# A change to a kernel

A Trainium2 kernel in raw Bass. Each change is traced through the code before it is run; then its result is given, and at the end why.

## The inputs

From the reference program:

~~~python
D_MODEL = 1024
BATCH = 1
SEQ = 128
DEPTH = 1
DEC_BATCH = 1
DEC_SEQ = 512
PAST_LEN = 256
GRID_W = 64
MIX_WIDTH = D_MODEL
ATTN_WIDTH = MIX_WIDTH // 2
N_HEADS = 8
HEAD_DIM = ATTN_WIDTH // N_HEADS
SGU_WIDTH = MIX_WIDTH - ATTN_WIDTH
SGU_GROUPS = 4
SGU_GROUP_DIM = SGU_WIDTH // SGU_GROUPS
CHUNK = 128
WIN_H_MAX = 8
WIN_W = 16
Q_BLOCK = 128
IN_WIDTH = 3 * ATTN_WIDTH + 2 * SGU_WIDTH
N_EXPERTS = 16
N_EXPERT_GROUPS = 4
EXPERTS_PER_GROUP = N_EXPERTS // N_EXPERT_GROUPS
TOP_K = 2
D_EXPERT = 256
EPS = 1e-6
NEG = -1e30
kernel_name = "hybrid_natten_sgu_moe_diffusion_step"
_drawn_inputs = setup_inputs
def setup_inputs(seed: int = 0) -> dict:
    key = jax.random.key(seed)
    ks = jax.random.split(key, 26)
    f32 = jnp.float32
    def nrm(k, shape, scale):
        return jax.random.normal(k, shape, f32) * scale
    D = D_MODEL
    kv_shape = (DEC_BATCH, DEPTH, PAST_LEN, N_HEADS, HEAD_DIM)
    return {
        "x_prompt": nrm(ks[0], (BATCH, SEQ, D), 1.0),
        "x_sample": nrm(ks[1], (DEC_BATCH, DEC_SEQ, D), 1.0),
        "cache_k": nrm(ks[2], kv_shape, 1.0),
        "cache_v": nrm(ks[3], kv_shape, 1.0),
        "c": nrm(ks[4], (DEC_BATCH, D), 1.0),
        "c_ctx": nrm(ks[5], (D,), 1.0),
        "w_ada": nrm(ks[6], (DEPTH, D, 6 * D), 0.5 * D ** -0.5),
        "b_ada": nrm(ks[7], (DEPTH, 6 * D), 0.02),
        "norm1_w": 1.0 + nrm(ks[8], (DEPTH, D), 0.02),
        "norm2_w": 1.0 + nrm(ks[9], (DEPTH, D), 0.02),
        "w_in": nrm(ks[10], (DEPTH, D, IN_WIDTH), D ** -0.5),
        "q_norm_w": 1.0 + nrm(ks[11], (DEPTH, HEAD_DIM), 0.02),
        "k_norm_w": 1.0 + nrm(ks[12], (DEPTH, HEAD_DIM), 0.02),
        "rpb": nrm(ks[13], (DEPTH, N_HEADS, 2 * WIN_H_MAX - 1, 2 * WIN_W - 1), 0.1),
        "w_sgu": nrm(ks[14], (DEPTH, SGU_GROUPS, CHUNK, CHUNK), CHUNK ** -0.5),
        "b_sgu": 1.0 + nrm(ks[15], (DEPTH, SGU_GROUPS, CHUNK), 0.1),
        "sgu_ln_w": 1.0 + nrm(ks[16], (DEPTH, SGU_GROUPS, SGU_GROUP_DIM), 0.02),
        "sgu_ln_b": nrm(ks[17], (DEPTH, SGU_GROUPS, SGU_GROUP_DIM), 0.02),
        "w_out": nrm(ks[18], (DEPTH, MIX_WIDTH, D), MIX_WIDTH ** -0.5),
        "w_router": nrm(ks[19], (D, N_EXPERTS), D ** -0.5),
        "b_router": nrm(ks[20], (N_EXPERTS,), 0.01),
        "w1": nrm(ks[21], (DEPTH, N_EXPERTS, D, D_EXPERT), D ** -0.5),
        "w3": nrm(ks[22], (DEPTH, N_EXPERTS, D, D_EXPERT), D ** -0.5),
        "w2": nrm(ks[23], (DEPTH, N_EXPERTS, D_EXPERT, D), D_EXPERT ** -0.5),
    }
def setup_inputs(seed=0):
    import zlib
    import numpy as np
    out = dict(_drawn_inputs(seed))
    spreads = {}
    factors = {'cache_k': 2.786,
     'norm1_w': 3.099,
     'q_norm_w': 29.331,
     'k_norm_w': 9.838,
     'rpb': 26.789,
     'sgu_ln_w': 22.547,
     'sgu_ln_b': 23.019,
     'norm2_w': 8.0,
     'b_sgu': 4.397,
     'b_router': 5.76}
    for name, (base, spread) in spreads.items():
        noise = np.random.default_rng([zlib.crc32(name.encode()), seed]).standard_normal(out[name].shape)
        drawn = base * np.exp(spread * noise) if base else spread * noise
        out[name] = __import__('jax').numpy.asarray(drawn.astype(out[name].dtype))
    for name, factor in factors.items():
        out[name] = (out[name] * factor).astype(out[name].dtype)
    return out
~~~

## The kernel

This version passes the check below. Parts that the changes do not touch are left out, as marked.

~~~python
from contextlib import ExitStack
import concourse.bass as bass
from concourse import mybir
F32 = mybir.dt.float32
F32R = mybir.dt.float32r
BF16 = mybir.dt.bfloat16
F16 = mybir.dt.float16
U32 = mybir.dt.uint32
I32 = mybir.dt.int32
ALU = mybir.AluOpType
ACT = mybir.ActivationFunctionType
X = mybir.AxisListType.X
P = 128
D = 1024
KD = D // P
# ... lines 16 to 19 left out
TILES = 5
TOK = TILES * P
CTX, LAT = 0, 1
# ... lines 23 to 31 left out
MAX_BLOCKS = EXPERTS + 10
SHARED = EXPERTS // 2 - 1
POOL_TILES = 3
NEG = -1e30
EPS = 1e-6
# ... lines 37 to 43 stand in the diff
     k_norm_w, rpb_runs, w_sgu_t, b_sgu, ln_w, ln_b, w_out, w_router, b_router, w1, w3, w2) = t_in
    y_prompt, y_sample, new_k, new_v = t_out
    ctx = ExitStack()
    with ctx:
        def sb(name, shape, dt=F32):
            return ctx.enter_context(nc.sbuf_tensor(name, shape, dt))
        def sb_both(name, n):
            with nc.sbuf_tensor(name, [P, n], F32) as plain:
                pass
            return plain, sb(name + "_r", [P, n], F32R)
        def sem(name):
            return ctx.enter_context(nc.semaphore(name))
        ada_rows = nc.dram_tensor("ada_rows", (6, 2, D), F32, kind="Internal").ap()
# ... lines 57 to 63 stand in the diff
        hT_hi = cat_r
        w13_raw = [big[:, v * 2 * D:(v + 1) * 2 * D] for v in range(2)]
        w13_hi = [big_r[:, a:a + CHUNK].rearrange("p (v n) -> p v n", v=2) for a in (3 * CHUNK, 2 * CHUNK)]
        w13_lo = [big_r[:, a:a + CHUNK].rearrange("p (v n) -> p v n", v=2) for a in (CHUNK, 4 * CHUNK)]
        y_in = [[big[:, (2 * t + j) * D:(2 * t + j + 1) * D] for j in range(2)] for t in range(TILES)]
        y_fin = [big[:, (2 * TILES + t) * D:(2 * TILES + t + 1) * D] for t in range(TILES)]
        hu, hu_r = sb_both("hu", KD * TOK + GROUPS * TOK)
        hT = hu[:, 0:KD * TOK].rearrange("p (k n) -> p k n", k=KD)
        w2_hi = [hu_r[:, s * 2 * D:(s + 1) * 2 * D] for s in range(2)]
        hT_lo = hu_r[:, 0:KD * TOK].rearrange("p (k n) -> p k n", k=KD)
        uT = hu[:, KD * TOK:].rearrange("p (g n) -> p g n", g=GROUPS)
# ... lines 75 to 83 left out
        qT = qk[:, 0:4 * TOK].rearrange("p (k n) -> p k n", k=4)
        kT = qk[:, 4 * TOK:8 * TOK].rearrange("p (k n) -> p k n", k=4)
# ... lines 86 to 102 left out
        hgT_hi, hgT_lo = [[a.rearrange("p (k n) -> p k n", k=KD) for a in ab] for ab in (
            (po_r[:, 0:D], hu_r[:, 6 * D:7 * D]), (po_r[:, D:2 * D], big_r[:, 5 * CHUNK:5 * CHUNK + D]))]
# ... lines 105 to 111 left out
        ada_s = sb("ada_s", [P, D])
        masks = {m: ada_s[:, i * P:(i + 1) * P] for i, m in enumerate(("left", "right", "from", "upto", "both"))}
        x1_part = [xt[:, D + s * 512:D + (s + 1) * 512] for s in range(2)]
        def sg_hi(j, t):
            if j < 3:
                return rs_r[:, j * TOK + t * P:j * TOK + (t + 1) * P]
            return rs_r[:, 3 * TOK:3 * TOK + P] if t == 0 else hu_r[:, 56 * P + (t - 1) * P:56 * P + t * P]
# ... lines 119 to 124 left out
        ident = sb("ident", [P, P])
        ones = sb("ones", [P, P])
        before = sb("before", [P, P], BF16)
# ... lines 128 to 131 left out
        def cut(n, shape=None, dt=F32):
# ... lines 133 to 135 left out
            return a if shape is None else a.rearrange(shape[0], **shape[1])
        cond = cut(16, ("p (c k) -> p c k", dict(c=2)))
        fold = cut(2)
        bcol = cut(16, ("p (v k) -> p v k", dict(v=2)))
        n1w = cut(8)
        colB = cut(16, ("p (k c) -> p k c", dict(c=2)))
        colA = cut(16, ("p (k c) -> p k c", dict(c=2)))
# ... lines 143 to 160 left out
            a = norms[:, r_at[0]:r_at[0] + n]
            r_at[0] += n
            return a
        banks = [ctx.enter_context(nc.psum_tensor(f"bank{i}", [P, 512], F32)) for i in range(8)]
        y_banks = ((banks[0], banks[1]), (banks[2], banks[7]))
# ... lines 166 to 172 stand in the diff
        ones_ready, n2_in, consts_ready, rstd_ready, norm_rstd_ready, n_rstd2 = [sem(n) for n in (
            "ones_ready", "n2_in", "consts_ready", "rstd_ready", "norm_rstd_ready", "n_rstd2")]
        silu_ready, ada_done, ada_copied, col_done, cols_ready = [sem(n) for n in (
            "silu_ready", "ada_done", "ada_copied", "col_done", "cols_ready")]
        ss_ready, ms_ready, xn_ready, xT_done, xT_act, xT_dve = [sem(n) for n in (
            "ss_ready", "ms_ready", "xn_ready", "xT_done", "xT_act", "xT_dve")]
        hi_free, hT_hi_ready, hT_val, hT_pool, hT_lo_ready, win_hi, win_lo, wout_hi, wout_lo = [sem(n) for n in (
            "hi_free", "hT_hi_ready", "hT_val", "hT_pool", "hT_lo_ready", "win_hi", "win_lo", "wout_hi", "wout_lo")]
        sg_hi_ready, sg_lo_ready, aT_lo_ready = [sem(n) for n in ("sg_hi_ready", "sg_lo_ready", "aT_lo_ready")]
        proj_done, proj_out, raw_ready, raw_normed, nT_done, nT_copied, normed_ms = [sem(n) for n in (
            "proj_done", "proj_out", "raw_ready", "raw_normed", "nT_done", "nT_copied", "normed_ms")]
        new_out, sgu_done, sgu_out, row_in, row_out = [sem(n) for n in (
            "new_out", "sgu_done", "sgu_out", "row_in", "row_out")]
        bm_ready, scored, win_ready, nmax_ready, exp_done, pT_done, pT_dve, pT_act = [sem(n) for n in (
            "bm_ready", "scored", "win_ready", "nmax_ready", "exp_done", "pT_done", "pT_dve", "pT_act")]
        pv_done, o_ready, aT_done, aT_copied = [sem(n) for n in ("pv_done", "o_ready", "aT_done", "aT_copied")]
        x_again, g1_in, bc_in, wout_done, x1_ready, ss2_ready, ms2_ready, h2_ready, h2_stored = [sem(n) for n in (
            "x_again", "g1_in", "bc_in", "wout_done", "x1_ready", "ss2_ready", "ms2_ready", "h2_ready", "h2_stored")]
        h2_out = [sem(f"h2_out{s}") for s in range(2)]
        h2T_done, h2T_act, h2T_dve, z_done, s_ready, m_ready, ranks_done, hot_ready, inv_done, table_ready = [
            sem(n) for n in ("h2T_done", "h2T_act", "h2T_dve", "z_done", "s_ready", "m_ready", "ranks_done",
                             "hot_ready", "inv_done", "table_ready")]
        hot_b_ready, gates_ready = sem("hot_b_ready"), sem("gates_ready")
        w13_in = [sem(f"w{1 + 2 * v}_in") for v in range(2)]
        w2_in = [sem(f"w2_in{s}") for s in range(2)]
        hg_in = [sem(f"hg_in{s}") for s in range(2)]
        hgT_done, hgT_hi_ready, hgT_lo_ready, w13_done, silu_done, hid_ready, hidT_done = [sem(n) for n in (
            "hgT_done", "hgT_hi_ready", "hgT_lo_ready", "w13_done", "silu_done", "hid_ready", "hidT_done")]
        hidT_hi_ready, hidT_lo_ready, w13_hi_ready, w13_lo_ready, w2_hi_ready, w2_lo_ready = [sem(n) for n in (
            "hidT_hi_ready", "hidT_lo_ready", "w13_hi_ready", "w13_lo_ready", "w2_hi_ready", "w2_lo_ready")]
        y_done, y_act, y_stored, idx_ready = [sem(n) for n in ("y_done", "y_act", "y_stored", "idx_ready")]
        back_in = [sem(f"back_in{t}") for t in range(TILES)]
# ... lines 205 to 212 stand in the diff
        slot_of = {key: slot for key, slot, _ in chunks}
        hi_slot = {key: hi for key, _, hi in chunks}
        nth_of = {key: sum(s == slot for _, s, _ in chunks[:n + 1]) for n, (key, slot, _) in enumerate(chunks)}
        def user_before(key, slot):
            for other, s, hi in reversed(chunks[:[c[0] for c in chunks].index(key)]):
                if slot in (s, hi):
                    return other
            return None
        ada_v = w_ada.rearrange("(p k) n -> p k n", k=KD)
        in_v = w_in.rearrange("(p k) n -> p k n", k=KD)
# ... lines 223 to 239 stand in the diff
            return ap[..., P + t - 1:TOK:4]
        steps = [(t, h) for t in range(TILES) for h in range(HEADS)]
        ada_first = (2, 20)
        ada_at = {first + k: (g, k) for g, first in enumerate(ada_first) for k in range(KD)}
        ada_ends = {first + KD - 1: g for g, first in enumerate(ada_first)}
# ... lines 245 to 250 left out
        def used(key):
            kind, j = key
            if kind == "ada":
                return (ada1_done, j + 1) if j < 4 else (ada_done, j // 4)
            if kind == "in":
                return proj_done, max(n for n, p in enumerate(proj) if p[0] == j) + 1
# ... lines 257 to 281 left out
        def _(sp):
            def store_rows(g):
                sp.wait_ge(rows_ready, g + 1)
                for q in range(4):
                    v, half = 2 + 2 * g + q // 2, q % 2
                    sp.dma_start(ada_rows[v, :, half * 512:(half + 1) * 512],
                                 ada_s[32 * q:32 * q + 2, g * 512:(g + 1) * 512]).then_inc(row_out, 16)
            for t in range(TILES):
                sp.dma_start(x_sb[:, t, :], tile_rows(x_prompt, x_sample, t)).then_inc(x_in[t], 16)
            for key, slot, _ in chunks:
                kind, j = key
                if (kind, j) == ("ada", 4):
                    sp.wait_ge(zero_ready, 1)
                    fill = slot_out[EXPERTS * P:].rearrange("(p b) (v n) -> p (b v) n", p=P, n=256)
                    sp.dma_start(fill, zero[:].unsqueeze(1).to_broadcast((P, fill.shape[1], 256))).then_inc(
# ... lines 297 to 303 left out
                src = {"ada": ada_v, "in": in_v, "out": out_v}[kind]
                sp.dma_start(ring[slot], src[:, :, 512 * j:512 * (j + 1)]).then_inc(ring_in[slot], 16)
# ... lines 306 to 353 left out
        def _(pool):
# ... lines 355 to 360 left out
            nc.gpsimd.memset(ones[:], 1.0).then_inc(ones_ready, 1)
# ... lines 362 to 366 left out
            nc.gpsimd.affine_select(out=ident[:], in_=ones[:], pattern=[[-1, P]], compare_op=ALU.is_equal,
                                    fill=0.0, base=0, channel_multiplier=1).then_inc(consts_ready, 1)
            nc.gpsimd.affine_select(out=before[:], in_=ones_b[:], pattern=[[1, P]], compare_op=ALU.is_gt,
                                    fill=0.0, base=0, channel_multiplier=-1).then_inc(consts_ready, 1)
            pool.wait_ge(consts_ready, 3)
            for t in range(TILES):
# ... lines 373 to 378 stand in the diff
            pool.dma_start(lnb, ln_b.partition_broadcast(P)).then_inc(norms_in, 16)
            pool.dma_start(bsg, b_sgu.partition_broadcast(P)).then_inc(norms_in, 16)
            pool.dma_start(wsT, w_sgu_t).then_inc(norms_in, 16)
            pool.dma_start(ckT, cache_kt).then_inc(cache_in, 16)
# ... lines 383 to 395 stand in the diff
                    out=masks[name], in_=src, pattern=[[side * GRID_H, COLS], [0, GRID_H]],
# ... lines 397 to 403 stand in the diff
            mask("upto", 0, -1, zero[:, 0:P])
            mask("both", 0, -1, masks["from"])
            for i, n in enumerate(rows):
                w = 4 if proj[n][1] == "gv" else HEADS
# ... lines 408 to 424 left out
            for piece, rel, name in (
                    (LEFT_EDGE, 0, "from"), (LEFT_EDGE + 1, 1, "right"), (INNER, -1, "left"), (INNER + 1, 0, "both"),
                    (INNER + 2, 1, "right"), (RIGHT_EDGE, -1, "left"), (RIGHT_EDGE + 1, 0, "upto")):
                for odd in range(2):
                    keys = bass.AP(slab.tensor, slab.offset + COLS * (rel + 1) + odd * RPB_W,
                                   [slab.ap[0], slab.ap[1], (1, COLS), (2 * RPB_W, GRID_H // 2)])
                    nc.gpsimd.tensor_tensor(
                        bm[:, :, piece, :].rearrange("p h (c a b) -> p h c a b", a=2, c=COLS)[:, :, :, odd], keys,
                        masks[name].rearrange("p (c a b) -> p c a b", a=2, c=COLS)[:, :, odd].unsqueeze(1).to_broadcast(
# ... lines 434 to 437 left out
            for cnd in range(2):
                pool.dma_start(g1b[:, cnd, :], ada_rows[2, cnd].partition_broadcast(P)).then_inc(g1_in, 16)
# ... lines 440 to 442 left out
            for cnd in range(2):
                for v in range(3):
                    pool.dma_start(bc[:, v, cnd, :], ada_rows[3 + v, cnd].partition_broadcast(P)).then_inc(bc_in, 16)
            for out, step, base, per_row in ((desc, -1, EXPERTS, 0), (iota_b, 1, 0, 0), (iota_p, 1, 0, 0),
                                             (first_slot, P, 0, 0), (next_blk, -P, P * (EXPERTS - 1), 0),
                                             (tokid, P, 0, 1)):
                nc.gpsimd.iota(out, pattern=[[step, out.shape[1]]], base=base, channel_multiplier=per_row,
# ... lines 450 to 454 left out
            nc.gpsimd.tensor_tensor(hot_bt.rearrange("p (t b) -> p t b", t=TILES),
                                    hot_b.rearrange("p (t b) -> p t b", t=TILES),
                                    tokid.unsqueeze(2).to_broadcast((P, TILES, 56)), ALU.mult).then_inc(hot_b_ready, 1)
# ... lines 458 to 461 left out
            def hold(i):
                nc.gpsimd.tensor_tensor(held[:, i:i + 1], mhalf[:, 0:1], mhalf[:, 0:1], ALU.mult)
# ... lines 464 to 488 left out
        def _(act):
            with nc.allow_non_contiguous_dma(reason="columns of the conditioning"):
# ... lines 491 to 497 left out
            def copy_xT(t):
                act.wait_ge(xT_done, t + 1)
                nc.scalar.activation(hT[:, 0:4, t * P:(t + 1) * P], banks[2 * (t % 3)][:].rearrange(
                    "p (k n) -> p k n", n=P), ACT.Copy).then_inc(xT_act, 1)
# ... lines 502 to 508 left out
            def split_hi(key, piece, ready):
                if piece == 0:
                    act.wait_ge(ring_in[slot_of[key]], 16 * nth_of[key])
                    last = user_before(key, hi_slot[key])
                    if last:
                        act.wait_ge(*used(last))
                ks = slice(2 * piece, 2 * piece + 2)
                nc.scalar.activation(ring_r[hi_slot[key]][:, ks, :], ring[slot_of[key]][:, ks, :],
                                     ACT.Copy).then_inc(ready, 1)
            for piece in range(4):
# ... lines 519 to 530 stand in the diff
                    act.wait_ge(raw_normed, i - 1)
                    if proj[rows[i - 2]][1] in ("q", "k"):
                        act.wait_ge(nT_done, i - 1)
                    if proj[rows[i - 2]] == (1, "k", 0):
                        act.wait_ge(new_out, 16)
# ... lines 536 to 542 left out
                else:
                    g, w = t
                    lo, hi = w * TOK // 2, (w + 1) * TOK // 2
                    nc.scalar.activation(uT[:, g, lo:hi], out[:, 0:hi - lo], ACT.Gelu_apprx_tanh).then_inc(proj_out, 1)
                for i, piece in split_at.get(n, ()):
                    split_hi(("in", in_order[i]), piece, win_hi)
# ... lines 549 to 554 left out
            def softmax(n):
                t, h = steps[n]
                bank = 2 * (n % 2)
# ... lines 558 to 564 left out
                if t:
# ... lines 566 to 568 left out
                    src = banks[bank + 1][:, 0:CACHE]
                else:
                    src = banks[bank + 1][:, 0:P]
# ... lines 572 to 585 left out
            def round_sg(j):
# ... lines 587 to 589 left out
                if j < 3:
                    nc.scalar.activation(rs_r[:, j * TOK:(j + 1) * TOK], row, ACT.Copy).then_inc(sg_hi_ready, 1)
# ... lines 592 to 594 left out
            for n in range(len(steps) + 2):
# ... lines 596 to 601 left out
                if 36 <= n < 40:
                    split_hi(("out", 0), n - 36, wout_hi)
                if n >= 2 and steps[n - 2][1] == HEADS - 1:
                    copy_aT(steps[n - 2][0])
            for piece in range(4):
                split_hi(("out", 1), piece, wout_hi)
# ... lines 608 to 630 left out
            def hgT_rounded(b, p):
# ... lines 632 to 634 left out
                for half in range(2):
                    nc.scalar.activation(hgT_hi[p][:, 4 * half:4 * half + 4, :], banks[4 + half][:].rearrange(
# ... lines 637 to 698 left out
        def _(dve):
# ... lines 700 to 705 left out
            def copy_xT(t):
                dve.wait_ge(xT_done, t + 1)
                V.tensor_copy(hT[:, 4:8, t * P:(t + 1) * P], banks[2 * (t % 3) + 1][:].rearrange(
                    "p (k n) -> p k n", n=P)).then_inc(xT_dve, 1)
            dve.wait_ge(consts_ready, 3)
            V.tensor_reduce(fold, ident[:, :].rearrange("p (q c) -> p c q", c=32)[:, 0:2, :], X,
                            ALU.add).then_inc(fold_ready, 1)
            for t in range(TILES):
                dve.wait_ge(ss_ready, t + 1)
                V.tensor_scalar(xms[:, t:t + 1], xss[:, t:t + 1], 1.0 / D, EPS, ALU.mult, ALU.add).then_inc(ms_ready, 1)
                dve.wait_ge(rstd_ready, t + 1)
                V.tensor_scalar(x_sb[:, t, :], x_sb[:, t, :], xr[:, t:t + 1], None, ALU.mult).then_inc(xn_ready, 1)
# ... lines 718 to 721 left out
            def split_lo(key, piece, made, ready):
                dve.wait_ge(*made)
                ks = slice(2 * piece, 2 * piece + 2)
                slot = slot_of[key]
                V.tensor_tensor(ring_r[slot][:, ks, :], ring[slot][:, ks, :],
                                ring_r[hi_slot[key]][:, ks, :].bitcast(F32), ALU.subtract).then_inc(ready, 1)
            for piece in range(4):
                split_lo(("in", 0), piece, (win_hi, piece + 1), win_lo)
            dve.wait_ge(small_in, 32)
# ... lines 731 to 740 stand in the diff
                    V.tensor_tensor(colB, col, b, ALU.add).then_inc(cols_ready, 1)
                else:
                    link(V.tensor_tensor(colA, col, b, ALU.add))
                    link(V.tensor_scalar(colA, colA, 1.0, None, ALU.add))
                    V.tensor_tensor(colA, colA, n1w.unsqueeze(2).to_broadcast((P, KD, 2)), ALU.mult).then_inc(cols_ready, 1)
# ... lines 746 to 768 stand in the diff
                n = rows[i]
                kind = proj[n][1]
                r = raw[i % 2]
                dve.wait_ge(proj_out, n + 1)
                if kind == "gv":
# ... lines 774 to 776 left out
                    link(V.tensor_scalar(mean, mean, -1.0 / P, None, ALU.mult))
                    link(V.tensor_tensor(g, g, mean.unsqueeze(2).to_broadcast((P, GROUPS, P)), ALU.add))
                    link(V.tensor_tensor(s, g, g, ALU.mult))
                    link(V.tensor_reduce(ssq[i % 2][:, 0:4], s, X, ALU.add))
                    V.tensor_scalar(msq[i % 2][:, 0:4], ssq[i % 2][:, 0:4], 1.0 / P, EPS, ALU.mult,
                                    ALU.add).then_inc(normed_ms, 1)
                else:
                    dve.wait_ge(raw_ready, i + 1)
                    link(V.tensor_reduce(ssq[i % 2], sq[i % 2].rearrange("p (h d) -> p h d", h=HEADS), X, ALU.add))
                    V.tensor_scalar(msq[i % 2], ssq[i % 2], 1.0 / HD, EPS, ALU.mult, ALU.add).then_inc(normed_ms, 1)
            def norm_tail(i):
                n = rows[i]
                _, kind, t = proj[n]
# ... lines 790 to 793 left out
                link(V.tensor_tensor(rv, rv, rsq[i % 2][:, 0:g].unsqueeze(2).to_broadcast((P, g, 512 // g)), ALU.mult))
                if kind == "gv":
                    link(V.tensor_tensor(r, r, lnw, ALU.mult))
                    V.tensor_tensor(vv[:, t, :], r, lnb, ALU.add).then_inc(raw_normed, 1)
                else:
                    V.tensor_tensor(rv, rv, (qw if kind == "q" else kw).unsqueeze(1).to_broadcast((P, HEADS, HD)),
                                    ALU.mult).then_inc(raw_normed, 1)
            def copy_nT(i):
                _, kind, t = proj[rows[i]]
                dve.wait_ge(nT_done, i + 1)
                V.tensor_copy((qT if kind == "q" else kT)[:, :, t * P:(t + 1) * P],
                              banks[4 + i % 2][:].rearrange("p (j n) -> p j n", n=P)).then_inc(nT_copied, 1)
            def split_next(n):
                for i, piece in split_at.get(n, ()):
                    split_lo(("in", in_order[i]), piece, (win_hi, 4 * i + piece + 1), win_lo)
            for n, (_, kind, t) in enumerate(proj):
                if n in row_no:
# ... lines 811 to 819 stand in the diff
                s = sq[t % 2].rearrange("p (g n) -> p g n", g=GROUPS)
                link(V.tensor_tensor(s, banks[4 + t % 2][:].rearrange("p (g n) -> p g n", g=GROUPS),
                                     bsg.rearrange("p (g n) -> p g n", g=GROUPS), ALU.add))
                V.tensor_tensor(positions(catT[:, 4:8, :], t), s, positions(uT, t), ALU.mult).then_inc(sgu_out, 1)
            def rest_sg(j):
                dve.wait_ge(sg_hi_ready, j + 1)
                if j < 3:
                    V.tensor_tensor(cat_r[:, 4 + j, :], catT[:, 4 + j, :], rs_r[:, j * TOK:(j + 1) * TOK].bitcast(F32),
                                    ALU.subtract).then_inc(sg_lo_ready, 1)
                else:
                    V.tensor_tensor(cat_r[:, 7, 0:P], catT[:, 7, 0:P], sg_hi(3, 0).bitcast(F32),
                                    ALU.subtract).then_inc(sg_lo_ready, 1)
                    V.tensor_tensor(cat_r[:, 7, P:], catT[:, 7, P:], hu_r[:, 56 * P:60 * P].bitcast(F32),
                                    ALU.subtract).then_inc(sg_lo_ready, 1)
            def rest_aT(t):
# ... lines 835 to 837 left out
                ts = slice(t * P, (t + 1) * P)
                V.tensor_tensor(att_lo[:, :, ts], banks[4][:].rearrange("p (j n) -> p j n", n=P),
                                cat_r[:, 0:4, ts].bitcast(F32), ALU.subtract).then_inc(aT_lo_ready, 1)
            def ada_group(g):
# ... lines 842 to 844 left out
                out = ada_s[:, g * 512:(g + 1) * 512]
# ... lines 846 to 850 left out
                V.scalar_tensor_tensor(out[0:64], out[0:64], 1.0, n2_q[0:64], ALU.add,
                                       ALU.mult).then_inc(rows_ready, 1)
            def largest(n):
                t, h = steps[n]
                bank = 2 * (n % 2)
                p = n % 2
                dve.wait_ge(scored, n + 1)
                if t == 0:
                    link(V.tensor_reduce(m_ctx[:, p:p + 1], banks[bank + 1][:, 0:P], X, ALU.max))
                    V.tensor_scalar(nmax[:, p:p + 1], m_ctx[:, p:p + 1], -1.0, None, ALU.mult).then_inc(nmax_ready, 1)
                    return
                _, nt, piece = span(t)
                dve.wait_ge(bias_ready, {1: 4, 4: 14}.get(t, 10))
                V.tensor_tensor_reduce(out=win[p][:, 0:nt * P], in0=banks[bank][:, 0:nt * P],
                                       in1=bm[:, h, piece:piece + nt, :].rearrange("p v n -> p (v n)"),
                                       scale=1.0, scalar=-3e38, op0=ALU.add, op1=ALU.max,
                                       accum_out=m_win[:, p:p + 1]).then_inc(win_ready, 1)
                link(V.tensor_reduce(m_ctx[:, p:p + 1], banks[bank + 1][:, 0:CACHE], X, ALU.max))
                dve.wait_ge(win_ready, n - HEADS + 1)
                V.tensor_scalar(nmax[:, p:p + 1], m_ctx[:, p:p + 1], m_win[:, p:p + 1], -1.0, ALU.max,
                                ALU.mult).then_inc(nmax_ready, 1)
# ... lines 872 to 880 left out
            def normalise(t):
# ... lines 882 to 891 left out
                V.tensor_tensor(o_row.rearrange("p (h d) -> p h d", h=HEADS),
                                banks[6][:].rearrange("p (h d) -> p h d", h=HEADS),
                                rsum.unsqueeze(2).to_broadcast((P, HEADS, HD)), ALU.mult).then_inc(o_ready, 1)
            for n in range(len(steps) + 2):
# ... lines 896 to 906 left out
                if 37 <= n < 41:
                    split_lo(("out", 0), n - 37, (wout_hi, n - 36), wout_lo)
            for piece in range(4):
                split_lo(("out", 1), piece, (wout_hi, 5 + piece), wout_lo)
            dve.wait_ge(g1_in, 32)
            dve.wait_ge(new_out, 32)
            def second_norm(t):
                cnd = LAT if t else CTX
                dve.wait_ge(ss2_ready, t + 1)
                V.tensor_scalar(xms[:, t:t + 1], xss[:, t:t + 1], 1.0 / D, EPS, ALU.mult, ALU.add).then_inc(ms2_ready, 1)
# ... lines 917 to 920 left out
                link(V.scalar_tensor_tensor(h2[t % 2], x_sb[:, t, :], xr[:, t:t + 1], bc[:, 1, cnd, :],
                                            ALU.mult, ALU.mult))
                V.tensor_tensor(h2[t % 2], h2[t % 2], bc[:, 0, cnd, :], ALU.add).then_inc(h2_ready, 1)
# ... lines 924 to 928 left out
            for n in range(2 * TILES):
                half, t = n // TILES, n % TILES
                cnd = LAT if t else CTX
# ... lines 932 to 990 left out
            V.tensor_tensor(hot_b.rearrange("p (s b) -> p s b", s=10), wide(blk_u, 10, 28),
                            iota_b.unsqueeze(1).to_broadcast((P, 10, 28)), ALU.is_equal).then_inc(hot_b_ready, 1)
            link(V.tensor_scalar(place_u, slot_u, P - 1, None, ALU.bitwise_and))
            for half in range(2):
                ss = slice(5 * half, 5 * half + 5)
                V.tensor_tensor(hot_s.rearrange("p (s n) -> p s n", s=10)[:, ss], wide(place_u[:, ss], 5, P),
                                iota_p.unsqueeze(1).to_broadcast((P, 5, P)), ALU.is_equal).then_inc(hot_ready, 1)
# ... lines 998 to 1002 left out
            link(V.tensor_tensor(cmp_e[:, 0:5], iota_b[:, 0:10].rearrange("p (i k) -> p i k", k=2)[:, :, 0],
                                 bend[:, 15:16].to_broadcast((P, 5)), ALU.is_lt))
# ... lines 1005 to 1009 left out
            for j, hot in enumerate((hot1, hot2)):
                link(V.tensor_tensor(tmp, scores_s, hot, ALU.mult))
# ... lines 1012 to 1014 left out
            link(V.tensor_tensor(gates, gate_s.rearrange("p (k t) -> p k t", k=2),
                                 t5b.unsqueeze(1).to_broadcast((P, 2, TILES)), ALU.mult))
            V.engine_nop().then_inc(gates_ready, 1)
            def w13_rest(b, v, p):
                dve.wait_ge(w13_hi_ready, 2 * b + v + 1)
                V.tensor_tensor(w13_lo[p][:, v, :], w13_raw[v], w13_hi[p][:, v, :].bitcast(F32),
                                ALU.subtract).then_inc(w13_lo_ready, 1)
            def w2_rest(b, p):
                dve.wait_ge(w2_hi_ready, b + 1)
                V.tensor_tensor(w2_lo[p][:, :], w2_raw[p][:, :], w2_hi[p].bitcast(F32),
                                ALU.subtract).then_inc(w2_lo_ready, 1)
            def hgT_rest(b, p):
                for half in range(2):
                    dve.wait_ge(hgT_hi_ready, 2 * b + half + 1)
                    ks = slice(4 * half, 4 * half + 4)
                    V.tensor_tensor(hgT_lo[p][:, ks, :], banks[4 + half][:].rearrange("p (j n) -> p j n", n=P),
                                    hgT_hi[p][:, ks, :].bitcast(F32), ALU.subtract).then_inc(hgT_lo_ready, 1)
            def hidT_rest(b):
                dve.wait_ge(hidT_hi_ready, b + 1)
                V.tensor_tensor(hidT_lo, banks[3][:, 0:2 * P].rearrange("p (j n) -> p j n", n=P),
                                hidT_hi.bitcast(F32), ALU.subtract).then_inc(hidT_lo_ready, 1)
            def hidden(b, p):
                dve.wait_ge(silu_done, b + 1)
                V.tensor_tensor(hid[p], banks[6][:, DE:2 * DE], sil, ALU.mult).then_inc(hid_ready, 1)
# ... lines 1039 to 1064 left out
            for t in range(TILES):
# ... lines 1066 to 1068 left out
                link(V.scalar_tensor_tensor(f, y_in[t][1], gates[:, 1, t:t + 1], f, ALU.mult, ALU.add))
                V.tensor_tensor(f, f, bc[:, 2, LAT if t else CTX, :], ALU.mult).then_inc(fin_moe, 1)
# ... lines 1071 to 1074 left out
        def _(pe):
            T = nc.tensor
            def arrived(key):
                slot = slot_of[key]
                pe.wait_ge(ring_in[slot], 16 * nth_of[key])
                return ring[slot]
            def three(out, lhs, rhs, start, stop):
                T.matmul(out, lhs[0], rhs[0], start=start, stop=False)
                T.matmul(out, lhs[0], rhs[1], start=False, stop=False)
                return T.matmul(out, lhs[1], rhs[0], start=False, stop=stop)
            def ada(j):
                w = arrived(("ada", j))
                if j >= 2:
                    pe.wait_ge(ada_copied, j - 1)
                for k in range(KD):
                    q = k % 4
                    ins = T.matmul(banks[6 + j % 2][32 * q:32 * (q + 1), :], silT[:, k, :], w[:, k, :],
                                   start=(k < 4), stop=(k >= 4))
                ins.then_inc(ada1_done, 1)
            pe.wait_ge(consts_ready, 3)
            pe.wait_ge(ones_ready, 4)
            for t in range(TILES):
                pe.wait_ge(xn_ready, t + 1)
                if t >= 3:
                    pe.wait_ge(xT_act, t - 2)
                    pe.wait_ge(xT_dve, t - 2)
                xrow = x_sb[:, t, :].rearrange("p (c k) -> p k c", k=KD)
                for k in range(KD):
                    ins = T.transpose(banks[2 * (t % 3) + k // 4][:, (k % 4) * P:(k % 4 + 1) * P], xrow[:, k, :],
                                      ident[:])
# ... lines 1105 to 1120 stand in the diff
                    pe.wait_ge(nT_copied, i - 1)
# ... lines 1122 to 1140 stand in the diff
                        ins = three(bank[:, 0:TOK // 2], [w[:, k, g * P:(g + 1) * P] for w in (w_hi, w_lo)],
                                    [h[:, k, ts] for h in (hT_hi, hT_lo)], k == 0, k == KD - 1)
                    else:
                        if kind == "gv" and t:
                            lhs = [positions(h[:, k, :], t) for h in (hT_hi, hT_lo)]
                        else:
# ... lines 1147 to 1154 stand in the diff
            for t in range(TILES):
                if t >= 2:
                    pe.wait_ge(sgu_out, t - 1)
                for g in range(GROUPS):
                    ins = T.matmul(banks[4 + t % 2][:, g * P:(g + 1) * P], vv[:, t, g * P:(g + 1) * P],
                                   wsT[:, g * P:(g + 1) * P], start=True, stop=True)
                ins.then_inc(sgu_done, 1)
            def ada_part(g, k):
                if k == 0 and g:
                    pe.wait_ge(rows_ready, g)
                for q in range(4):
                    w = arrived(("ada", 4 + 4 * g + q))
                    ins = T.matmul(banks[7][32 * q:32 * (q + 1), :], silT[:, k, :], w[:, k, :], start=(k == 0),
# ... lines 1168 to 1170 left out
            def scores(n):
                t, h = steps[n]
                hp, lo = h // 2, HD * (h % 2)
                bank = 2 * (n % 2)
# ... lines 1175 to 1177 left out
                if t == 0:
                    T.matmul(banks[bank + 1][:, 0:P], q, kT[lo:lo + HD, hp, 0:P], start=True,
# ... lines 1180 to 1182 left out
                T.matmul(banks[bank][:, 0:nt * P], q, kT[lo:lo + HD, hp, (1 + first) * P:(1 + first + nt) * P],
                         start=True, stop=True)
                T.matmul(banks[bank + 1][:, 0:CACHE], q, ckT[lo:lo + HD, hp, :], start=True,
                         stop=True).then_inc(scored, 1)
            def prob_T(n):
# ... lines 1188 to 1198 left out
                for j in range(key_tiles(t)):
                    bank, at_ = (4, j) if j < 3 else (5, j - 3)
                    ins = T.transpose(banks[bank][:, at_ * P:(at_ + 1) * P], probs[n % 2][:, j * P:(j + 1) * P], ident[:])
# ... lines 1202 to 1204 left out
            def values(n):
# ... lines 1206 to 1213 left out
                for j in range(nk):
# ... lines 1215 to 1220 left out
                    ins = T.matmul(banks[6][:, lo:lo + HD], pT[n % 2][:, j, :], v, start=(j == 0),
                                   stop=(j == nk - 1))
                ins.then_inc(pv_done, 1)
            def att_T(t):
                pe.wait_ge(o_ready, t + 1)
                for j in range(4):
                    ins = T.transpose(banks[4][:, j * P:(j + 1) * P], o_row[:, j * P:(j + 1) * P], ident[:])
# ... lines 1228 to 1244 left out
            def router(t):
# ... lines 1246 to 1250 left out
                for k in range(KD):
                    ins = T.transpose(banks[4 + k // 4][:, (k % 4) * P:(k % 4 + 1) * P], hrow[:, k, :], ident[:])
# ... lines 1253 to 1255 left out
                for k in range(KD):
                    ins = T.matmul(banks[6][:, t * EXPERTS:(t + 1) * EXPERTS], h2T[:, k, :], wr_sb[:, k, :],
                                   start=(k == 0), stop=(k == KD - 1))
                ins.then_inc(z_done, 1)
            for n in range(2 * TILES):
                half, t = n // TILES, n % TILES
                key = ("out", half)
                w_hi, w_lo = ring_r[hi_slot[key]], ring_r[slot_of[key]]
                if n >= 4:
                    pe.wait_ge(x1_ready, n - 3)
                ts = slice(t * P, (t + 1) * P)
                for k in range(KD):
                    if t == 0 and k % 2 == 0:
                        pe.wait_ge(wout_lo, 4 * half + k // 2 + 1)
# ... lines 1270 to 1357 left out
def kernel(x_prompt, x_sample, cache_k, cache_v, c, c_ctx, w_ada, b_ada, norm1_w, norm2_w, w_in, q_norm_w, k_norm_w,
# ... lines 1359 to 1385 left out
    ins = [nc.dram_tensor(n, arrays[n].shape, mybir.dt.from_np(arrays[n].dtype), kind="ExternalInput").ap()
           for n in _INS]
# ... lines 1388 to 1391 left out
    def in_order(x):
# ... lines 1393 to 1395 left out
~~~

## The check

Each version is built for the chip and then run in the instruction-level simulator with its race detector on. The run must end, and the outputs must be finite and agree with the reference within bounds. A version can fail by a data race, a semaphore race, a deadlock, NaN or inf, wrong values, a read of memory that it has not written, or a refusal by the build. The simulator fills memory that was never written with NaN and refuses most reads of bytes that still belong to an earlier tile.

## Change 1, to the kernel above

~~~diff
--- before.py
+++ after.py
@@ -37,7 +37,7 @@
 CHUNK = KD * 512
 RING = 4
 COND = 32
-LAT_DVE = 5
+FIRST = 4
 INNER, LEFT_EDGE, RIGHT_EDGE = 0, 3, 5
 def build(nc, t_in, t_out):
     (x_prompt, x_sample, cache_kt, cache_v, c, c_ctx, w_ada, b_ada, norm1_w, norm2_w, w_in, q_norm_w,
@@ -57,7 +57,7 @@
         h2_rows = nc.dram_tensor("h2_rows", (TOK, D), F32, kind="Internal").ap()
         slot_out = nc.dram_tensor("slot_out", (MAX_BLOCKS * P, D), F32, kind="Internal").ap()
         big, big_r = sb_both("big", RING * CHUNK + KD * TOK)
-        ring = [big[:, s * CHUNK:(s + 1) * CHUNK].rearrange("p (k n) -> p k n", k=KD) for s in range(RING)]
+        ring = [big[:, s * CHUNK:(s + 1) * CHUNK].rearrange("p (k n) -> p k n", k=KD) for s in range(RING + 1)]
         catT = big[:, RING * CHUNK:].rearrange("p (k n) -> p k n", k=KD)
         ring_r = [big_r[:, s * CHUNK:(s + 1) * CHUNK].rearrange("p (k n) -> p k n", k=KD) for s in range(RING)]
         cat_r = big_r[:, RING * CHUNK:].rearrange("p (k n) -> p k n", k=KD)
@@ -166,7 +166,7 @@
         cond_in, small_in, norms_in, cache_in, slab_in = [sem(n) for n in (
             "cond_in", "small_in", "norms_in", "cache_in", "slab_in")]
         x_in = [sem(f"x_in{t}") for t in range(TILES)]
-        ring_in = [sem(f"ring_in{s}") for s in range(RING)]
+        ring_in = [sem(f"ring_in{s}") for s in range(RING + 1)]
         zero_ready, slots_zeroed, bias_ready = sem("zero_ready"), sem("slots_zeroed"), sem("bias_ready")
         fold_ready, ada1_done, bias_zeroed, rows_ready = [sem(n) for n in (
             "fold_ready", "ada1_done", "bias_zeroed", "rows_ready")]
@@ -205,8 +205,8 @@
         fin_first, fin_moe, fin_ready, fin_last, fin_out = [sem(n) for n in (
             "fin_first", "fin_moe", "fin_ready", "fin_last", "fin_out")]
         dve_step, pool_step, act_step = [sem(n) for n in ("dve_step", "pool_step", "act_step")]
-        chunks = [(("in", 0), 0, 3), (("ada", 0), 1, None), (("ada", 1), 2, None), (("ada", 2), 1, None),
-                  (("ada", 3), 2, None), (("in", 1), 1, 2), (("in", 2), 0, 3), (("in", 4), 1, 2), (("in", 3), 0, 3),
+        chunks = [(("in", 0), 0, 3), (("ada", 0), 1, None), (("ada", 1), 2, None), (("ada", 2), RING, None),
+                  (("ada", 3), 1, None), (("in", 1), 2, 1), (("in", 2), 0, 3), (("in", 4), 1, 2), (("in", 3), 0, 3),
                   (("ada", 4), 1, None), (("ada", 5), 2, None), (("ada", 6), 0, None), (("ada", 7), 3, None),
                   (("ada", 8), 1, None), (("ada", 9), 2, None), (("ada", 10), 0, None), (("ada", 11), 3, None),
                   (("out", 0), 0, 3), (("out", 1), 1, 2)]
@@ -223,17 +223,19 @@
         out_v = w_out.rearrange("(k p) n -> p k n", k=KD)
         def tile_rows(prompt, sample, t):
             return prompt if t == 0 else sample[(t - 1) * P:t * P]
-        proj = [(0, "q", t) for t in range(TILES)] + [(1, "k", t) for t in range(TILES)] \
+        proj = [(0, "q", t) for t in (1, 2, 3, 4, 0)] + [(1, "k", t) for t in range(TILES)] \
             + [(2, "v", t) for t in range(TILES)] + [(4, "gv", t) for t in range(TILES)] \
             + [(3, "gu", (g, half)) for g in range(GROUPS) for half in range(2)]
         rows = [n for n, p in enumerate(proj) if p[1] in ("q", "k", "gv")]
         row_no = {n: i for i, n in enumerate(rows)}
         in_order = (0, 1, 2, 4, 3)
         split_at = {}
-        for i in range(1, len(in_order)):
+        for i in range(2, len(in_order)):
             n0 = min(n for n, p in enumerate(proj) if p[0] == in_order[i - 1])
-            for piece, t in enumerate((1, 2, 3, 3)):
+            for piece, t in enumerate((0, 0, 1, 1) if i == 2 else (1, 2, 3, 3)):
                 split_at.setdefault(n0 + t, []).append((i, piece))
+        def proj_bank(n):
+            return banks[6] if n == FIRST else banks[n % 4]
         def positions(ap, t):
             if t == 0:
                 return ap[..., 0:P]
@@ -373,6 +375,7 @@
                 pool.wait_ge(ms_ready, t + 1)
                 nc.gpsimd.tensor_tensor(xr[:, t:t + 1], xms[:, t:t + 1], mhalf[:, 0:1], ALU.pow).then_inc(rstd_ready, 1)
             pool.wait_ge(zero_ready, 1)
+            pool.wait_ge(ring_in[slot_of["ada", 3]], 16 * nth_of["ada", 3])
             pool.dma_start(qw, q_norm_w.partition_broadcast(P)).then_inc(norms_in, 16)
             pool.dma_start(kw, k_norm_w.partition_broadcast(P)).then_inc(norms_in, 16)
             pool.dma_start(lnw, ln_w.partition_broadcast(P)).then_inc(norms_in, 16)
@@ -383,13 +386,6 @@
             pool.dma_start(cv, cache_v.rearrange("(t p) d -> p t d", p=P)).then_inc(cache_in, 16)
             pool.dma_start(wr_sb[:], w_router.rearrange("(p k) n -> p k n", k=KD)).then_inc(cache_in, 16)
             pool.dma_start(brt, b_router.partition_broadcast(P)).then_inc(cache_in, 16)
-            pool.wait_ge(cols_ready, 2)
-            pool.wait_ge(xT_act, TILES)
-            pool.wait_ge(xT_dve, TILES)
-            for k in range(LAT_DVE, KD):
-                pool.wait_ge(hT_hi_ready, KD + k + 1)
-                nc.gpsimd.tensor_scalar(hT[:, k, P:], hT[:, k, P:], colA[:, k, LAT:LAT + 1], colB[:, k, LAT:LAT + 1],
-                                        ALU.mult, ALU.add).then_inc(hT_pool, 1)
             def mask(name, rel, side, src):
                 first = GRID_H * COLS * rel
                 link(nc.gpsimd.affine_select(
@@ -397,7 +393,7 @@
                     compare_op=ALU.is_ge, fill=NEG,
                     base=(first + GRID_H * HALF_W + GRID_H - 1) if side > 0 else GRID_H * (HALF_W - 1) - first,
                     channel_multiplier=-side))
-            pool.wait_ge(col_done, 2)
+            pool.wait_ge(col_done, 4)
             mask("left", -1, 1, zero[:, 0:P])
             mask("right", 1, -1, zero[:, 0:P])
             mask("from", 0, 1, zero[:, 0:P])
@@ -519,12 +515,14 @@
                 split_hi(("in", 0), piece, win_hi)
             act.wait_ge(cols_ready, 2)
             act.wait_ge(xT_dve, TILES)
-            for cnd, ts in ((CTX, slice(0, P)), (LAT, slice(P, TOK))):
+            for cnd, ts in ((LAT, slice(P, TOK)), (CTX, slice(0, P))):
                 for k in range(KD):
                     nc.scalar.activation(hT_hi[:, k, ts], hT[:, k, ts], ACT.Identity, scale=colA[:, k, cnd:cnd + 1],
                                          bias=colB[:, k, cnd:cnd + 1]).then_inc(hT_hi_ready, 1)
+            for piece in range(4):
+                split_hi(("in", in_order[1]), piece, win_hi)
             for n, (_, kind, t) in enumerate(proj):
-                out = banks[n % 4]
+                out = proj_bank(n)
                 act.wait_ge(proj_done, n + 1)
                 i = row_no.get(n)
                 if i is not None and i >= 2:
@@ -731,10 +729,10 @@
             for v in range(2):
                 for half in range(2):
                     dve.wait_ge(ada1_done, 2 * v + half + 1)
-                    if v and not half:
-                        dve.wait_ge(col_done, v)
+                    if v:
+                        dve.wait_ge(col_done, half + 1)
                     V.tensor_copy(ada_s[:, half * 512:(half + 1) * 512], banks[6 + half][:]).then_inc(ada_copied, 1)
-                dve.wait_ge(col_done, v + 1)
+                dve.wait_ge(col_done, 2 * v + 2)
                 col = banks[5][:, 0:16].rearrange("p (k c) -> p k c", c=2)
                 b = bcol[:, v, :].unsqueeze(2).to_broadcast((P, KD, 2))
                 if v == 0:
@@ -746,23 +744,16 @@
             dve.wait_ge(cols_ready, 2)
             dve.wait_ge(xT_act, TILES)
             dve.wait_ge(xT_dve, TILES)
-            for k in range(KD):
-                dve.wait_ge(hT_hi_ready, k + 1)
-                V.tensor_scalar(hT[:, k, 0:P], hT[:, k, 0:P], colA[:, k, CTX:CTX + 1], colB[:, k, CTX:CTX + 1],
-                                ALU.mult, ALU.add).then_inc(hT_val, 1)
-            dve.wait_ge(hT_val, KD)
-            V.tensor_tensor(hT_lo[:, :, 0:P], hT[:, :, 0:P], hT_hi[:, :, 0:P].bitcast(F32),
-                            ALU.subtract).then_inc(hT_lo_ready, 1)
-            for k in range(KD):
-                if k < LAT_DVE:
-                    dve.wait_ge(hT_hi_ready, KD + k + 1)
-                    V.tensor_scalar(hT[:, k, P:], hT[:, k, P:], colA[:, k, LAT:LAT + 1], colB[:, k, LAT:LAT + 1],
+            for i, (cnd, ts) in enumerate(((LAT, slice(P, TOK)), (CTX, slice(0, P)))):
+                for k in range(KD):
+                    dve.wait_ge(hT_hi_ready, KD * i + k + 1)
+                    V.tensor_scalar(hT[:, k, ts], hT[:, k, ts], colA[:, k, cnd:cnd + 1], colB[:, k, cnd:cnd + 1],
                                     ALU.mult, ALU.add).then_inc(hT_val, 1)
-                    dve.wait_ge(hT_val, KD + k + 1)
-                else:
-                    dve.wait_ge(hT_pool, k - LAT_DVE + 1)
-                V.tensor_tensor(hT_lo[:, k, P:], hT[:, k, P:], hT_hi[:, k, P:].bitcast(F32),
-                                ALU.subtract).then_inc(hT_lo_ready, 1)
+                    dve.wait_ge(hT_val, KD * i + k + 1)
+                    V.tensor_tensor(hT_lo[:, k, ts], hT[:, k, ts], hT_hi[:, k, ts].bitcast(F32),
+                                    ALU.subtract).then_inc(hT_lo_ready, 1)
+            for piece in range(4):
+                split_lo(("in", in_order[1]), piece, (win_hi, 4 + piece + 1), win_lo)
             dve.wait_ge(norms_in, 96)
             link(V.tensor_scalar(qw, qw, HD ** -0.5, None, ALU.mult))
             def norm_head(i):
@@ -811,9 +802,9 @@
                     i = row_no[n]
                     norm_head(i)
                     norm_tail(i)
-                    if 1 <= i <= 2 * TILES:
-                        copy_nT(i - 1)
                 split_next(n)
+                if 1 <= row_no.get(n, 0) <= 2 * TILES:
+                    copy_nT(row_no[n] - 1)
             dve.wait_ge(proj_out, len(proj))
             for t in range(TILES):
                 dve.wait_ge(sgu_done, t + 1)
@@ -1105,16 +1096,26 @@
                 ins.then_inc(xT_done, 1)
             pe.wait_ge(silu_ready, 1)
             pe.wait_ge(fold_ready, 1)
-            for v in range(2):
-                for half in range(2):
-                    ada(2 * v + half)
-                pe.wait_ge(ada_copied, 2 * v + 2)
-                if v:
-                    pe.wait_ge(cols_ready, v)
+            def columns(j):
+                pe.wait_ge(ada_copied, j + 1)
+                if j == 2:
+                    pe.wait_ge(cols_ready, 1)
+                half = j % 2
+                part = ada_s[:, half * 512:(half + 1) * 512].rearrange("c (p k) -> c k p", k=KD)
                 for k in range(KD):
-                    ins = T.matmul(banks[5][:, 2 * k:2 * k + 2], ada_s[:, :].rearrange(
-                        "c (p k) -> c k p", k=KD)[:, k, :], fold, start=True, stop=True)
+                    ins = T.matmul(banks[5][64 * half:64 * half + 64, 2 * k:2 * k + 2], part[:, k, :], fold, start=True,
+                                   stop=True)
                 ins.then_inc(col_done, 1)
+            def keep_busy(out):
+                T.matmul(out, ident[:], ones[:].unsqueeze(1).to_broadcast((P, out.shape[1] // P, P)), start=True, stop=True)
+            for j in range(4):
+                ada(j)
+                if j == 0:
+                    pe.wait_ge(xT_act, TILES)
+                    pe.wait_ge(xT_dve, TILES)
+                columns(j)
+                if j in (1, 2):
+                    keep_busy(banks[4][:])
             def norm_T(i):
                 pe.wait_ge(raw_normed, i + 1)
                 if i >= 2:
@@ -1122,19 +1123,30 @@
                 for j in range(4):
                     ins = T.transpose(banks[4 + i % 2][:, j * P:(j + 1) * P], raw[i % 2][:, j * P:(j + 1) * P], ident[:])
                 ins.then_inc(nT_done, 1)
+            w_hi, w_lo = ring_r[hi_slot["in", 0]], ring_r[slot_of["in", 0]]
+            for k in range(KD):
+                if k % 2 == 0:
+                    pe.wait_ge(win_lo, k // 2 + 1)
+                pe.wait_ge(hT_lo_ready, k + 1)
+                for n in range(FIRST):
+                    t = proj[n][2]
+                    ins = three(proj_bank(n)[:], [h[:, k, t * P:(t + 1) * P] for h in (hT_hi, hT_lo)],
+                                (w_hi[:, k, :], w_lo[:, k, :]), k == 0, k == KD - 1)
+                    if k == KD - 1:
+                        ins.then_inc(proj_done, 1)
             for n, (col, kind, t) in enumerate(proj):
+                if n < FIRST:
+                    continue
                 key, i = ("in", col), in_order.index(col)
                 w_hi, w_lo = ring_r[hi_slot[key]], ring_r[slot_of[key]]
-                if n == 0:
-                    pe.wait_ge(hT_lo_ready, 1)
-                bank = banks[n % 4]
-                if n >= 4:
+                bank = proj_bank(n)
+                if n > FIRST:
                     pe.wait_ge(proj_out, n - 3)
                 for k in range(KD):
                     if t == 0 and k % 2 == 0 or kind == "gu" and t == (0, 0) and k % 2 == 0:
                         pe.wait_ge(win_lo, 4 * i + k // 2 + 1)
-                    if n == 1:
-                        pe.wait_ge(hT_lo_ready, k + 2)
+                    if n == FIRST:
+                        pe.wait_ge(hT_lo_ready, KD + k + 1)
                     if kind == "gu":
                         g, half = t
                         ts = slice(half * TOK // 2, (half + 1) * TOK // 2)
@@ -1147,8 +1159,8 @@
                             lhs = [h[:, k, t * P:(t + 1) * P] for h in (hT_hi, hT_lo)]
                         ins = three(bank[:], lhs, (w_hi[:, k, :], w_lo[:, k, :]), k == 0, k == KD - 1)
                 ins.then_inc(proj_done, 1)
-                if 1 <= n <= 2 * TILES:
-                    norm_T(n - 1)
+                if n - FIRST < 2 * TILES:
+                    norm_T(n - FIRST)
             pe.wait_ge(raw_normed, 3 * TILES)
             pe.wait_ge(norms_in, 96)
             pe.wait_ge(nT_copied, 2 * TILES)
~~~

### Trace

1. Hunks in order.
- `LAT_DVE` goes; `FIRST = 4` comes.
- `ring` gets a fifth slot, big[16384:20480], and `ring_in` a fifth semaphore.
- `chunks`: ("ada",2) to slot 4, ("ada",3) to slot 1, ("in",1) to slot 2 with hi 1.
- `proj`: q tiles in order 1,2,3,4,0. `split_at` starts at i=2. `proj_bank` puts n=4 in bank 6.
- Pool: a new wait on ring_in[1]; the hT work is removed; masks wait `col_done, 4`.
- ACT: LAT before CTX, then the whole hi split of ("in",1).
- DVE: new `col_done` counts, a hT loop with 16 increments of `hT_lo_ready`, an early lo split, `copy_nT` after `split_next`.
- PE: `columns(j)` per half into bank 5, `keep_busy` in bank 4, a k-outer pass over n=0..3, `norm_T(n - FIRST)`.

2. Fifth slot. `big` has 4*4096 + 8*640 = 21504 columns, so 20480 is inside. The slot overlays catT/cat_r, and `hT_hi = cat_r`. Can ACT write hT_hi while ada(2) still reads slot 4? ACT waits `cols_ready, 2`; DVE raises that after `col_done, 4`, which PE raises after ada(2) and ada(3). Ordered. Whether early scratch output elsewhere uses that region lies in left-out lines.

3. Slot reuse. For ada 3, slot 1, `user_before` gives ada 0: ada1_done 1. For in 1, slot 2 gives ada 1: ada1_done 2, and its hi slot 1 gives ada 3: ada1_done 4. For in 2, slots 0 and 3 give in 0: the last q is n=4, so proj_done 5. For in 4, slots 1 and 2 both give in 1: proj_done 10. For in 3: proj_done 15. `nth_of` gives ada 3 2, so its arrival is 32. The SP lines applying the slot waits are left out; the ACT ones are printed. On ring_in[1] the second load follows PE's wait for the first, so two loads never share the count in flight.

4. Pool's wait for ring_in[1] >= 32. Could it close a cycle? ada 3 needs ada1_done 1, from PE's ada(0), which needs `silu_ready`, `fold_ready`, transposes and rstd values that Pool has already issued. The norms loads come after, and DVE asks for `norms_in, 96` only after the hT loop. No cycle in printed lines.

5. Removed Pool waits: cols_ready 2, xT_act, xT_dve, hT_hi_ready. Masks write ada_s[0:640], which spans both halves. `col_done, 4` is raised after all four reads, and each of the four DVE copies precedes its own read. `hT_pool` has no printed waiter left.

6. Conditioning by hand. PE ada(0) fills bank 6; DVE copies, ada_copied 1. PE waits for all xT copies, so bank 5 is free of tile 2's transposes, then columns(0) writes partitions 0..63. Columns (p k) of a 512 half give 64 p values; half 1 lands on 64..127, equal to the old p order. The output starts at 64 with M=64, a column start the Trainium skill's TensorE page permits. DVE v=0 reads all 128 partitions at col_done 2 and raises cols_ready 1. v=1: half 0 needs col_done 1, half 1 needs 2, so ada_s is not overwritten early. ada(2) needs ada_copied 1 and ada(3) needs 2. columns(2) waits ada_copied 3 and cols_ready 1, so colB's read of bank 5 is finished. DVE's last wait is col_done 4 and PE reaches it.

7. `keep_busy(banks[4][:])`: rhs is ones broadcast to (P,4,P), 512 elements, fp32, one bank. ident and ones are covered by consts_ready 3 and ones_ready 4. Bank 4 held tile 2's transposes, read by ACT; xT_act 5 was waited for. The next writer is norm_T(0) on the same engine, and matmuls complete in program order by the skill's TensorE page. Its 3-D rhs against a 2-D out has equal element counts; no printed line shows a builder check on it.

8. hT loop. ACT raises hT_hi_ready 1..8 for LAT and 9..16 for CTX. DVE i=0,k=0: wait 1, update hT in place, hT_val 1, subtract, hT_lo_ready 1. Middle i=0,k=7: 8, 8. Last i=1,k=7: 16, 16, 16. hT_lo shares hT's bytes; ACT has read each slice before DVE changes it. ACT's own copies of hT are covered by PE's xT_act wait leading to cols_ready.

9. PE first pass: t=1..4, k waits hT_lo_ready k+1, exactly the LAT slices; win_lo 1..4. Four groups open together occupy banks 0..3, one each, so no `start` clears another. The xT readers are done. proj_done rises in n order 1..4. n=4: t=0, waits 9..16, bank 6, whose ada(2) content was copied before columns(2) ran. From n=5 on everything in hT is ready.

10. Bank reuse. n=5, bank 1, waits proj_out 2, so n=1 is out. n=8, bank 0, waits 5; the last user was n=0. n=9 waits 6, so n=5 is out. Bank 6 has no later projection.

11. Is there a cycle among nT_done, proj_out and raw_normed? ACT n=2 needs raw_normed 1 and nT_done 1; norm_T(0) follows n=4, which has no proj_out wait. n=5 needs proj_out 2, which ACT gives without any nT_done. n=6 needs proj_out 3, available after norm_T(0). norm_T(2) needs raw_normed 3 and nT_copied 1, given by DVE at i=1. n=7 needs proj_out 4, so nT_done 2 from norm_T(1). Middle: norm_T(5) at n=9 needs raw_normed 6, nT_copied 4; DVE i=4 gives the copy. Last: norm_T(9) at n=13 needs raw_normed 10, nT_copied 8; DVE i=8 gives it. copy_nT(9) runs at i=10, n=15, and nT_done 10 is there by n=13. No cycle.

12. Splits. in 1: win_hi 5..8 before the loops, matched by `4 + piece + 1`; PE n=5 waits win_lo 5..8. in 2: pieces at n=5,5,6,6, win_hi 9..12. ACT at n=5 waits for in 2's load, needing proj_done 5, already reached. DVE at n=6 finishes before PE n=10 wants 12, and proj_out 7 needs only nT_done 5 from n=8. Putting copy_nT(4) behind split_next(5) holds up only norm_T(6) at n=10. in 4 at n=11..13 and in 3 at n=16..18 need proj_done 10 and 15. Closed.

13. Values: q tiles keep their t through `copy_nT`, and k tile 0 stays at n=5, so `(1, "k", 0)` still matches. The sums keep their k order.

14. The counts, banks and ring slots close. The riskiest new access is the load of ada 2 over cat_r, closed against hT_hi by `act.wait_ge(cols_ready, 2)`. Residual doubt is early scratch in unseen lines and the broadcast rhs. The forecast is a pass.

Verdict before the run: it passes the check (chance of passing: 77 in 100).

### Result

The version passed the check. It also gave the right result on a Trainium2 chip.

## Why change 1 passed

A near version deadlocked:

~~~text
DeadlockException: Deadlock detected!
simulate(): machine quiescent with 53 timeline(s) still parked — deadlock:
  core 0 I-1564: parked on SemWait { wait: SyncWait { sync_type: semaphore, id: 155, ant_name: Some("nT_done"), wait_mode: sem_ge_imm, wait_value: Some(7), wait_reg: None }, receive_overhead_ns: 7 }
  core 0 I-2988: parked on SemWait { wait: SyncWait { sync_type: semaphore, id: 145, ant_name: Some("win_lo"), wait_mode: sem_ge_imm, wait_value: Some(10), wait_reg: None }, receive_overhead_ns: 29 }
~~~

From that version to this one:

~~~diff
--- before.py
+++ after.py
@@ -233,5 +233,5 @@
         for i in range(2, len(in_order)):
             n0 = min(n for n, p in enumerate(proj) if p[0] == in_order[i - 1])
-            for piece, t in enumerate((1, 2, 3, 3)):
+            for piece, t in enumerate((0, 0, 1, 1) if i == 2 else (1, 2, 3, 3)):
                 split_at.setdefault(n0 + t, []).append((i, piece))
         def proj_bank(n):
@@ -803,7 +803,7 @@
                     norm_head(i)
                     norm_tail(i)
-                    if 1 <= i <= 2 * TILES:
-                        copy_nT(i - 1)
                 split_next(n)
+                if 1 <= row_no.get(n, 0) <= 2 * TILES:
+                    copy_nT(row_no[n] - 1)
             dve.wait_ge(proj_out, len(proj))
             for t in range(TILES):
~~~

The tight place is the queue order around `norm_T(n - FIRST)`. The transpose for row i now follows projection i + 4, where the earlier kernel had `norm_T(n - 1)`, a lag of one.

In the near version the pieces of `("in", 2)` sat at n = 6, 7, 8, 8, and `copy_nT(i - 1)` stood before `split_next(n)`. At n = 7 the Vector queue waits in `copy_nT(6)` for nT_done 7, which `norm_T(6)` gives after projection 10. Projection 10 needs win_lo 9 to 12. Piece 0 had raised 9; piece 1, which raises 10, lay behind the copy. The message matches: one timeline on nT_done 7, one on win_lo 10. It names no engines; PE for win_lo is clear from the code. The nT_done waiter is likely the Vector copy. The Scalar queue's `act.wait_ge(nT_done, i - 1)` at n = 8 also asks for 7, ahead of hi pieces 2 and 3.

With `(0, 0, 1, 1) if i == 2`, all four pieces fall at n = 5, 5, 6, 6, and splits precede copies. Scalar's wait at n = 6 is nT_done 5, given after projection 8, so win_lo 12 comes without projection 10. By count the retiming alone suffices; either edit alone was not run. The rule comes from the code: each engine's instructions are issued in order, so no wait before a split may need a projection that needs that split.

The trace in hindsight. The forecast was right. Step 12 decided it: pieces at n=5,5,6,6, win_hi 9..12, and proj_out 7 needing only nT_done 5 from n=8, all before projection 10. Step 11 supplied the lag of four and its first, middle and last trips. The pass settles in simulation the doubts about the broadcast operand of `keep_busy` and early scratch use under the fifth ring slot; the right result on the chip agrees. Step 3's slot waits on the SP queue rested on left-out lines.

To carry over. When a consumer on one engine is delayed by several trips (here `norm_T` from one projection behind to four), recount every wait that stands in front of the work producing the next chunk, on each in-order queue, at the trip where the chunk changes.
